# A change to a kernel

A Trainium2 kernel in Tile. Each change is traced through the code before it is run; then its result is given, and at the end why.

## The inputs

From the reference program:

~~~python
D_MODEL = 1024
BATCH = 1
SEQ = 1024
DEPTH = 1
N_META = 16
D_CONV = D_MODEL
CONV_WIDTH = 31
N_HEADS = 8
HEAD_DIM = 128
N_KV_HEADS = 2
N_IDX_HEADS = 8
IDX_DIM = 64
TOPK_MAX = 256
D_FF = 2816
FFN_CONV_WIDTH = 3
ROPE_THETA = 10000.0
Q_BLOCK = 128
EPS = 1e-6
META_BONUS = 1e30
COLS = (
    2 * D_CONV,
    N_HEADS * HEAD_DIM,
    N_KV_HEADS * HEAD_DIM,
    N_KV_HEADS * HEAD_DIM,
    N_IDX_HEADS * IDX_DIM,
    IDX_DIM,
    N_IDX_HEADS,
    2 * D_MODEL,
)
D_IN_PROJ = sum(COLS)
kernel_name = "hybrid_conformer_dsa_gated_block"
_drawn_inputs = setup_inputs
def setup_inputs(seed: int = 0) -> dict:
    key = jax.random.key(seed)
    ks = jax.random.split(key, 20)
    f32 = jnp.float32
    def nrm(k, shape, scale):
        return jax.random.normal(k, shape, f32) * scale
    def gain(k, shape):
        return 1.0 + 0.05 * jax.random.normal(k, shape, f32)
    return {
        "x": jax.random.normal(ks[0], (BATCH, SEQ, D_MODEL), f32),
        "meta_tokens": nrm(ks[1], (N_META, D_MODEL), 1.0),
        "mix_norm_g": gain(ks[2], (DEPTH, D_MODEL)),
        "w_in": nrm(ks[3], (DEPTH, D_MODEL, D_IN_PROJ), D_MODEL ** -0.5),
        "conv_ln_g": gain(ks[4], (DEPTH, D_CONV)),
        "conv_ln_b": nrm(ks[5], (DEPTH, D_CONV), 0.01),
        "conv_dw_w": nrm(ks[6], (DEPTH, CONV_WIDTH, D_CONV), CONV_WIDTH ** -0.5),
        "conv_dw_b": nrm(ks[7], (DEPTH, D_CONV), 0.01),
        "conv_pw_out": nrm(ks[8], (DEPTH, D_CONV, D_MODEL), D_CONV ** -0.5),
        "attn_w_o": nrm(ks[9], (DEPTH, N_HEADS * HEAD_DIM, D_MODEL), (N_HEADS * HEAD_DIM) ** -0.5),
        "w_merge_out": nrm(ks[10], (DEPTH, D_MODEL, D_MODEL), D_MODEL ** -0.5),
        "ffn_norm_g": gain(ks[11], (DEPTH, D_MODEL)),
        "ffn_up": nrm(ks[12], (DEPTH, D_MODEL, 2 * D_FF), D_MODEL ** -0.5),
        "ffn_dw_w": nrm(ks[13], (DEPTH, FFN_CONV_WIDTH, 2 * D_FF), FFN_CONV_WIDTH ** -0.5),
        "ffn_dw_b": nrm(ks[14], (DEPTH, 2 * D_FF), 0.01),
        "ffn_down": nrm(ks[15], (DEPTH, D_FF, D_MODEL), D_FF ** -0.5),
        "final_norm_g": gain(ks[16], (D_MODEL,)),
    }
def setup_inputs(seed=0):
    import zlib
    import numpy as np
    out = dict(_drawn_inputs(seed))
    spreads = {}
    factors = {'conv_ln_g': 2.789, 'conv_ln_b': 8.0, 'conv_dw_b': 8.0, 'ffn_dw_b': 8.0}
    for name, (base, spread) in spreads.items():
        noise = np.random.default_rng([zlib.crc32(name.encode()), seed]).standard_normal(out[name].shape)
        drawn = base * np.exp(spread * noise) if base else spread * noise
        out[name] = __import__('jax').numpy.asarray(drawn.astype(out[name].dtype))
    for name, factor in factors.items():
        out[name] = (out[name] * factor).astype(out[name].dtype)
    return out
~~~

## The kernel

This version passes the check below. Parts that the changes do not touch are left out, as marked.

~~~python
import math
from contextlib import ExitStack
import numpy as np
import concourse.bass as bass
import concourse.tile as tile
from concourse import mybir
from concourse._compat import with_exitstack
from concourse.masks import make_identity
F32 = mybir.dt.float32
F32R = mybir.dt.float32r
I32 = mybir.dt.int32
BF16 = mybir.dt.bfloat16
AF = mybir.ActivationFunctionType
ALU = mybir.AluOpType
PSUM = bass.MemoryType.PSUM
DRAM = bass.MemoryType.DRAM
P = 128
D = 1024
KT = D // P
SEQ = 1024
NMETA = 16
L = SEQ + NMETA
PAD = 4
LC = L + PAD
NCH = 3
CW = LC // NCH
M0 = PAD + NMETA
Q0 = M0 - 2
LQ = LC - Q0
QW = LQ // NCH
NH, NG, HD = 8, 2, 128
IH, ID = 8, 64
NB = SEQ // P
# ... lines 34 to 40 stand in the diff
MBIG = -1.0e30
META_BONUS = 1.0e30
ISC = 1.0 / math.sqrt(HD)
def _key_chunks(n):
    k = -(-n // 512)
    w = -(-n // k)
    w += w % 2
    out, c = [], 0
    while c < n:
        out.append((c, min(w, n - c)))
        c += w
    return out
V_MG, V_LG, V_LB, V_DB, V_FG, V_OG = (8 * i for i in range(6))
V_DW = 48
V_FW = V_DW + KT * CONVW
V_FB = V_FW + 2 * FT * 3
# ... lines 57 to 83 stand in the diff
        wlist.append((src, nk))
        return len(wlist) - 1
    def wload(i):
        src, nk = wlist[i]
        raw = base.tile([P, KT * P], F32, tag="wr", bufs=3, name=f"wr{i}")
        nc.sync.dma_start(raw[:, :nk * P], src)
        wh = base.tile([P, KT * P], F32R, tag="wh", bufs=2, name=f"wh{i}")
        wl = base.tile([P, KT * P], F32R, tag="wl", bufs=2, name=f"wl{i}")
        act.copy(wh[:, :nk * P], raw[:, :nk * P])
        pool.tensor_tensor(wl[:, :nk * P], raw[:, :nk * P], f(wh)[:, :nk * P], op=ALU.subtract)
        wdone[i] = (wh, wl)
    LOOK = 1
    def wget(i):
# ... lines 97 to 103 stand in the diff
    others = [("k", g, w_k[g]) for g in range(NG)] + [("q", h, w_q[h]) for h in range(NH)] \
        + [("g", i, w_gate[i]) for i in range(16)]
# ... lines 106 to 129 stand in the diff
                              start=(k == 0 and pi == 0), stop=(k == nk - 1 and pi == 2))
    def c3(ap, w):
# ... lines 132 to 193 stand in the diff
                pe.matmul(ps[:m, :WV], lhsT=hx[k][:, c0:c0 + m], rhs=wx[k // 4][:, ws],
                          start=(k == 0 and pi == 0), stop=(k == KT - 1 and pi == 2))
        if b == 0:
            act.copy(vm, ps[:M0, :NG * HD])
        else:
# ... lines 199 to 218 stand in the diff
    act.copy(kxh[:, :LC], kx[:, :LC])
    dve.tensor_tensor(kxl[:, :LC], kx[:, :LC], f(kxh)[:, :LC], op=ALU.subtract)
    sc = [None] + [sp.tile([P, M0 + P * (j + 1)], F32, name=f"sc{j}") for j in range(1, NB)]
    for j in range(1, NB):
# ... lines 223 to 248 stand in the diff
                        dve.tensor_scalar(dst, r[:, :n], wq[:, j, h:h + 1], None, op0=ALU.mult)
                    else:
                        dve.scalar_tensor_tensor(dst, r[:, :n], wq[:, j, h:h + 1], dst, op0=ALU.mult, op1=ALU.add)
# ... lines 252 to 257 stand in the diff
    kneed, kstat = kk_t[:, :NJ], kk_t[:, NJ:]
    u = base.tile([P, NJ], I32, name="u")
    cand = base.tile([P, NJ], I32, name="cand")
    xn = base.tile([P, NJ], I32, name="xn")
    nthr = base.tile([P, NJ], I32, name="nthr")
    cond = base.tile([P, NJ], I32, name="cond")
# ... lines 264 to 269 stand in the diff
        for j in range(1, NB):
            n = P * (j + 1) + NMETA
            junk = sp.tile([P, LC], BF16, tag="junk", bufs=1, name=f"jk{it}_{j}")
            act.activation(junk[:, :n], sc[j][:, PAD:PAD + n], AF.Sign, bias=nthr.bitcast(F32)[:, j - 1:j],
                           accum_out=cnt[:, j - 1:j])
    def topk_search():
        pool.memset(nthr, 0)
# ... lines 277 to 296 stand in the diff
            dve.tensor_tensor(nthr, src, xn, op=ALU.bitwise_xor)
            dve.tensor_scalar(thr, nthr, -(2 ** 31), None, op0=ALU.bitwise_xor)
            tf = thr.bitcast(F32)
            for j in range(1, NB):
                n = P * (j + 1) + NMETA
                junk = sp.tile([P, LC], BF16, tag="junk", bufs=1, name=f"jkc{step}_{j}")
                dve.tensor_scalar(junk[:, :n], sc[j][:, PAD:PAD + n], tf[:, j - 1:j], 0.0,
                                  op0=(ALU.is_ge if step == 0 else ALU.is_gt), op1=ALU.add,
                                  accum_out=(cnt if step == 0 else gcnt)[:, j - 1:j])
            if step == 0:
                dve.tensor_tensor(cond, cnt, kneed, op=ALU.is_ge)
                dve.copy_predicated(u, cond, cand)
            yield
        dve.tensor_tensor(cnt, kneed, gcnt, op=ALU.subtract)
# ... lines 311 to 318 stand in the diff
            dve.tensor_scalar(cum[:, :n], sc[j], tf[:, j - 1:j], MBIG, op0=ALU.is_lt, op1=ALU.mult)
            dve.scalar_tensor_tensor(sc[j], eq[:, :n], MBIG, cum[:, :n], op0=ALU.mult, op1=ALU.add)
            yield
    c128, s128 = ft("c128"), ft("s128")
    nc.sync.dma_start(c128[:, :LC], tab128[0])
    nc.sync.dma_start(s128[:, :LC], tab128[1])
# ... lines 325 to 331 stand in the diff
        for w in range(1, CONVW):
            dve.scalar_tensor_tensor(acc[:, :LQ], g[:, w:w + LQ], dwh[:, i * CONVW + w:i * CONVW + w + 1],
# ... lines 334 to 346 stand in the diff
            next(tk, None)
# ... lines 348 to 424 stand in the diff
    nc.sync.dma_start(mty, mask_tiny)
    kh, kl, vh, vl = [], [], [], []
# ... lines 427 to 447 stand in the diff
        dve.tensor_tensor_reduce(pt_, lg[:NH, :M0], mty, 1.0, NEG, op0=ALU.add, op1=ALU.max, accum_out=mx[:, 0:1])
        dve.tensor_scalar(mx[:, 1:2], mx[:, 0:1], -ISC, None, op0=ALU.mult)
# ... lines 450 to 478 stand in the diff
            msk = m0t if j == 0 else sc[j]
# ... lines 480 to 486 stand in the diff
                                         (NEG if ci == 0 else sm[:, ci - 1:ci]), op0=ALU.add, op1=ALU.max,
                                         accum_out=sm[:, ci:ci + 1])
            nch = len(chunks)
# ... lines 490 to 496 stand in the diff
        pts = st[h, p]
        nkb = 2 * p + 2
# ... lines 499 to 506 stand in the diff
        dve.tensor_tensor(mt[:, 1, :], tp[:M0, :2 * P], f(mt)[:, 0, :], op=ALU.subtract)
        for e in range(2):
# ... lines 509 to 515 stand in the diff
                def dst(t):
                    return t[:, :4 * 2 * P].rearrange("p (b q) -> p b q", q=2 * P)[:, :n, e * P:(e + 1) * P]
                src = tp[:, :n * P].rearrange("p (b q) -> p b q", q=P)
                act.copy(dst(th_[gi]), src)
                dve.tensor_tensor(dst(tl_[gi]), src, dst(f(th_[gi])), op=ALU.subtract)
        st[h, p] = (th_, tl_, mt)
    def att_pv(h, p):
# ... lines 523 to 529 stand in the diff
        for kb in range(nkb):
            q0 = P if kb == nkb - 1 else 0
            rs_ = slice((kb % 4) * 2 * P + q0, (kb % 4 + 1) * 2 * P)
            vs = slice(kb * P, (kb + 1) * P)
            for pi, (vv, tt) in enumerate(((vh, th_), (vl, th_), (vh, tl_))):
                pe.matmul(ov[:, q0:2 * P], lhsT=vv[g][:, vs], rhs=tt[kb // 4][:, rs_], start=False,
# ... lines 536 to 542 stand in the diff
            if p == 1 and h + 1 < NH:
                load_q(h + 1)
            att_logits(h, p)
        if 1 <= n <= len(steps):
# ... lines 547 to 647 stand in the diff
def _chan(a):
    c = a.shape[-1]
    return np.moveaxis(a, -1, 0).reshape((c // P, P) + a.shape[:-1]).swapaxes(0, 1).reshape(P, -1)
def _rope_tables(half):
    inv = (10000.0 ** (-np.arange(half, dtype=np.float64) / half)).astype(np.float32)
    pos = np.arange(-PAD, L, dtype=np.float32)
    ang = inv[:, None] * pos[None, :]
    c, s = np.cos(ang), np.sin(ang)
    rep = P // (2 * half)
    return np.ascontiguousarray(np.stack([np.tile(np.concatenate([c, c]), (rep, 1)),
                                          np.tile(np.concatenate([-s, s]), (rep, 1))]).astype(np.float32))
def layout(inputs):
    g = {k: np.asarray(v) for k, v in inputs.items()}
    stream = np.concatenate([np.zeros((PAD, D), np.float32), g["meta_tokens"], g["x"][0]], axis=0)
    a = {}
    a["xT"] = np.ascontiguousarray(stream.T.reshape(KT, P, LC).transpose(1, 0, 2))
# ... lines 664 to 670 left out
    u, q, k, v, qi, ki, wi, gt = (w[:, o[i]:o[i + 1]] for i in range(8))
# ... lines 672 to 675 left out
    a["w_pw"], a["w_o"], a["w_merge"] = (_tiles(g[n][0]) for n in ("conv_pw_out", "attn_w_o", "w_merge_out"))
    a["w_up"] = _tiles(g["ffn_up"][0][:, order])
    a["w_down"] = _tiles(g["ffn_down"][0])
# ... lines 679 to 703 left out
~~~

## The check

Each version is built for the chip and then run in the instruction-level simulator with its race detector on. The run must end, and the outputs must be finite and agree with the reference within bounds. A version can fail by a data race, a semaphore race, a deadlock, NaN or inf, wrong values, a read of memory that it has not written, or a refusal by the build. The simulator fills memory that was never written with NaN and refuses most reads of bytes that still belong to an earlier tile. Tile gives a tile its slot at its first write; tiles of one tag take their slots in the order in which the code first writes them, while other ready work may be reordered; a deadlock over slots is found when the kernel is built.

## Change 1, to the kernel above

~~~diff
--- before.py
+++ after.py
@@ -34,7 +34,7 @@
 CONVW = 31
 DFF = 2816
 FT = DFF // P
-FGROUPS = [5, 5, 4, 4, 4]
+FGROUPS = [5, 5, 5, 4, 3]
 TOPK = 256
 EPS = 1e-6
 NEG = -3.0e38
@@ -57,27 +57,23 @@
 NVEC = V_FB + 2 * FT
 @with_exitstack
 def body(ctx: ExitStack, tc: tile.TileContext, xT, vecs, w_idx, w_vw, w_conv, w_k, w_q, w_gate,
-         w_pw, w_o, w_merge, w_up, w_down, tab128, tab64, topk_rows, mask0, mask_tiny, out, dbg=None):
+         w_pw, w_o, w_merge, w_up, w_down, tab128, tab64, topk_rows, mask0, mask_tiny, out):
     nc = tc.nc
     dve, act, pool, pe = nc.vector, nc.scalar, nc.gpsimd, nc.tensor
     def f(t):
         return t.bitcast(F32)
+    def urgent():
+        return tc.high_priority(offset=600)
     base = ctx.enter_context(tc.tile_pool(name="base", bufs=1))
     dram = ctx.enter_context(tc.tile_pool(name="dram", bufs=1, space=DRAM))
-    NF = 35
+    psp = ctx.enter_context(tc.tile_pool(name="psp", bufs=1, space=PSUM))
+    PS = psp.tile([P, 8, 512], F32, name="PS")
+    NF = 31
     FW = LC + 12
-    def ft(name, dtype=F32, shape=None):
-        return base.tile(shape or [P, FW], dtype, tag="F", bufs=NF, name=name)
-    vec = base.tile([P, NVEC], F32, name="vec")
-    nc.sync.dma_start(vec, vecs)
-    ident = base.tile([P, P], F32, name="ident")
-    make_identity(nc, ident)
-    ones = base.tile([P, P], F32, name="ones")
-    pool.memset(ones, 1.0)
-    dwh = base.tile([P, KT * CONVW], F32, name="dwh")
-    dve.tensor_scalar(dwh, vec[:, V_DW:V_DW + KT * CONVW], 0.5, None, op0=ALU.mult)
-    def vcol(i):
-        return vec[:, i:i + 1]
+    def ft(name, dtype=F32):
+        return base.tile([P, FW], dtype, tag="F", bufs=NF, name=name)
+    def tmp(name, dtype=F32):
+        return base.tile([P, FW], dtype, tag="T", bufs=4, name=name)
     wlist = []
     wdone = {}
     def wadd(src, nk):
@@ -97,7 +93,7 @@
         for j in range(i, min(i + LOOK + 1, len(wlist))):
             if j not in wdone:
                 wload(j)
-        return wdone[i]
+        return wdone.pop(i) if i in wdone else None
     ix_kidx = wadd(w_idx[4], KT)
     ix_qidx = [wadd(w_idx[i], KT) for i in range(4)]
     units = []
@@ -106,24 +102,29 @@
     oi = 0
     for i in range(KT):
         units.append(("conv", i, (wadd(w_conv[2 * i + 1], KT), wadd(w_conv[2 * i], KT))))
-        n = 4 if i >= KT - 2 else 3
+        n = 2 if i < KT - 1 else len(others)
         for o in others[oi:oi + n]:
             units.append((o[0], o[1], wadd(o[2], KT)))
         oi += n
-    assert oi == len(others)
     ix_pw = [wadd(w_pw[m], KT) for m in range(KT)]
     ix_wo = [wadd(w_o[m], KT) for m in range(KT)]
     ix_mg = [wadd(w_merge[m], KT) for m in range(KT)]
     ix_up, ix_dn = [], []
     t0 = 0
-    for n in FGROUPS:
-        ix_up += [wadd(w_up[i], KT) for i in range(2 * t0, 2 * (t0 + n))]
-        ix_dn.append([wadd(w_down[m][:, t0:t0 + n, :], n) for m in range(KT)])
+    for gi, n in enumerate(FGROUPS):
+        ups = [wadd(w_up[i], KT) for i in range(2 * t0, 2 * (t0 + n))]
+        if gi > 0:
+            last = ix_dn[-1]
+            wlist.insert(last[0], wlist.pop(ups[0]))
+            ups[0], ix_dn[-1] = last[0], [i + 1 for i in last]
+        ix_up += ups
+        if gi < len(FGROUPS) - 1:
+            ix_dn.append([wadd(w_down[m][:, t0:t0 + n, :], n) for m in range(KT)])
         t0 += n
-    def mm(ps, w, rh, rl, nk, cols):
+    def mm(ps, w, rh, rl, nk, cols, woff=0):
         wh, wl = w
         for k in range(nk):
-            sl = slice(k * P, (k + 1) * P)
+            sl = slice(woff + k * P, woff + (k + 1) * P)
             for pi, (ww, rr) in enumerate(((wh, rh), (wh, rl), (wl, rh))):
                 for ci, (c0, n) in enumerate(cols):
                     pe.matmul(ps[:, ci, :n], lhsT=ww[:, sl], rhs=rr[k][:, c0:c0 + n],
@@ -132,62 +133,92 @@
         return ap.rearrange("p (c n) -> p c n", n=w)
     LCOLS = [(CW * i, CW) for i in range(NCH)]
     QCOLS = [(QW * i, QW) for i in range(NCH)]
-    d_q = [dram.tile([P, LC], F32, name=f"dq{h}") for h in range(NH)]
+    LQCOLS = [(Q0 + QW * i, QW) for i in range(NCH)]
+    d_q = [dram.tile([P, LQ], F32, name=f"dq{h}") for h in range(NH)]
     d_th = [dram.tile([P, LQ], F32, name=f"dth{i}") for i in range(16)]
     d_za = [dram.tile([P, LQ], F32, name=f"dza{i}") for i in range(KT)]
-    ps0 = tc.tile_pool(name="ps0", bufs=2, space=PSUM)
-    pp = ps0.__enter__()
-    def psm(name, pl=None):
-        return (pl or pp).tile([P, NCH, 512], F32, tag="mm", bufs=2, name=name)
-    def pss(name):
-        return pp.tile([P, 512], F32, tag="s", bufs=2, name=name)
-    def rstd_from(ssum, n, name):
-        v = ft(name + "v")[:, :n]
-        r = ft(name + "r")[:, :n]
-        t = ft(name + "t")[:, :n]
-        dve.tensor_scalar(v, ssum, 1.0 / D, EPS, op0=ALU.mult, op1=ALU.add)
+    turn = {"mm": 0, "s": 0}
+    def psm():
+        turn["mm"] ^= 1
+        return PS[:, 3 * turn["mm"]:3 * turn["mm"] + 3, :]
+    def bank(key, banks):
+        i = turn.get(key, 0)
+        turn[key] = i + 1
+        return PS[:, banks[i % len(banks)], :]
+    xs = [ft(f"x{k}") for k in range(KT)]
+    vec = base.tile([P, NVEC], F32, name="vec")
+    WV = NG * HD + IH
+    wvr = [tmp(f"wvr{i}") for i in range(2)]
+    for c in range(NCH):
+        cs = slice(c * CW, (c + 1) * CW)
+        for k in range(KT):
+            nc.sync.dma_start(xs[k][:, cs], xT[:, k, cs])
+        if c == 0:
+            nc.sync.dma_start(vec, vecs)
+            for i in range(2):
+                nc.sync.dma_start(wvr[i][:, :4 * WV], w_vw[:, 4 * i:4 * i + 4, :])
+    ident = base.tile([P, P], F32, name="ident")
+    make_identity(nc, ident)
+    ones = base.tile([P, 1], F32, name="ones")
+    pool.memset(ones, 1.0)
+    def vcol(i):
+        return vec[:, i:i + 1]
+    def stat_mm(dst, src, c0, w, nb):
+        for b in range(nb):
+            pe.matmul(dst[:w, b:b + 1], lhsT=src[:, c0 + b * w:c0 + (b + 1) * w], rhs=ones, start=True, stop=True)
+    def rstd_small(src, w, n, name):
+        v = base.tile([P, 9], F32, tag="stv", bufs=2, name=name + "v")[:w, :n]
+        r = base.tile([P, 9], F32, tag="str", bufs=2, name=name + "r")[:w, :n]
+        t = base.tile([P, 9], F32, tag="stt", bufs=2, name=name + "t")[:w, :n]
+        dve.tensor_scalar(v, src[:w, :n], 1.0 / D, EPS, op0=ALU.mult, op1=ALU.add)
         act.activation(t, v, AF.Sqrt)
         dve.reciprocal(r, t)
-        dve.tensor_tensor(t, r, r, op=ALU.mult)
-        dve.tensor_tensor(t, t, v, op=ALU.mult)
-        dve.tensor_scalar(t, t, -0.5, 1.5, op0=ALU.mult, op1=ALU.add)
-        dve.tensor_tensor(r, r, t, op=ALU.mult)
+        dve.tensor_tensor(t, r, v, op=ALU.mult)
+        dve.scalar_tensor_tensor(t, t, -0.5, r, op0=ALU.mult, op1=ALU.mult)
+        dve.scalar_tensor_tensor(r, t, 1.5, r, op0=ALU.add, op1=ALU.mult)
         return r
+    def bcast_mm(dst, small, w, b0, nb):
+        for b in range(nb):
+            pe.matmul(dst[:, b * w:(b + 1) * w], lhsT=small[:, b0 + b:b0 + b + 1].to_broadcast([w, P]),
+                      rhs=ident[:w, :w], start=True, stop=True)
     hh = [ft(f"hh{k}", F32R) for k in range(KT)]
     hl = [ft(f"hl{k}", F32R) for k in range(KT)]
-    xs = [ft(f"x{k}") for k in range(KT)]
+    BW = CW // 3
+    sc_pool = tc.tile_pool(name="sc", bufs=1)
+    sp = sc_pool.__enter__()
     for c in range(NCH):
         cs = slice(c * CW, (c + 1) * CW)
-        ssum = pss(f"ssum{c}")
+        acc = tmp(f"acc{c}")
+        act.activation(acc[:, :CW], xs[0][:, cs], AF.Square)
+        for k in range(1, KT):
+            sq = sp.tile([P, 512], F32, tag="r", bufs=3, name=f"sq{c}_{k}")
+            act.activation(sq[:, :CW], xs[k][:, cs], AF.Square)
+            dve.tensor_tensor(acc[:, :CW], acc[:, :CW], sq[:, :CW], op=ALU.add)
+        stat_mm(PS[:, 0, :], acc, 0, BW, 3)
+        r = rstd_small(PS[:, 0, :], BW, 3, f"n1_{c}")
+        bcast_mm(PS[:, 1 + c, :], r, BW, 0, 3)
         for k in range(KT):
-            nc.sync.dma_start(xs[k][:, cs], xT[:, k, cs])
-            sq = ft(f"sq{c}_{k}")
-            act.activation(sq[:, :CW], xs[k][:, cs], AF.Square)
-            pe.matmul(ssum[:, :CW], lhsT=ones, rhs=sq[:, :CW], start=(k == 0), stop=(k == KT - 1))
-        rs = rstd_from(ssum[:, :CW], CW, f"n1_{c}")
-        for k in range(KT):
-            dve.scalar_tensor_tensor(xs[k][:, cs], xs[k][:, cs], vcol(V_MG + k), rs, op0=ALU.mult, op1=ALU.mult)
+            dve.scalar_tensor_tensor(xs[k][:, cs], xs[k][:, cs], vcol(V_MG + k), PS[:, 1 + c, :CW], op0=ALU.mult, op1=ALU.mult)
             act.copy(hh[k][:, cs], xs[k][:, cs])
-            pool.tensor_tensor(hl[k][:, cs], xs[k][:, cs], f(hh[k])[:, cs], op=ALU.subtract)
+            (dve if c == 0 and k % 2 else pool).tensor_tensor(hl[k][:, cs], xs[k][:, cs], f(hh[k])[:, cs], op=ALU.subtract)
+        if c == 0:
+            wvh, wvl = [], []
+            for i in range(2):
+                th, tl = ft(f"wvh{i}", F32R), ft(f"wvl{i}", F32R)
+                with urgent():
+                    act.copy(th[:, :4 * WV], wvr[i][:, :4 * WV])
+                    pool.tensor_tensor(tl[:, :4 * WV], wvr[i][:, :4 * WV], f(th)[:, :4 * WV], op=ALU.subtract)
+                wvh.append(th)
+                wvl.append(tl)
     del xs
-    sc_pool = tc.tile_pool(name="sc", bufs=1)
-    sp = sc_pool.__enter__()
+    dwh = base.tile([P, KT * CONVW], F32, name="dwh")
+    dve.tensor_scalar(dwh, vec[:, V_DW:V_DW + KT * CONVW], 0.5, None, op0=ALU.mult)
     vf = [ft(f"vf{g}") for g in range(NG)]
     vm = base.tile([M0, NG * HD], F32, name="vm")
     wq = base.tile([P, NB, IH], F32, name="wq")
-    WV = NG * HD + IH
-    wvh, wvl = [], []
-    for i in range(2):
-        raw = ft(f"wvr{i}")
-        nc.sync.dma_start(raw[:, :4 * WV], w_vw[:, 4 * i:4 * i + 4, :])
-        th, tl = ft(f"wvh{i}", F32R), ft(f"wvl{i}", F32R)
-        act.copy(th[:, :4 * WV], raw[:, :4 * WV])
-        pool.tensor_tensor(tl[:, :4 * WV], raw[:, :4 * WV], f(th)[:, :4 * WV], op=ALU.subtract)
-        wvh.append(th)
-        wvl.append(tl)
     for b in range(NB + 1):
         c0, m = (0, M0) if b == 0 else (M0 + P * (b - 1), P)
-        ps = pss(f"psv{b}")
+        ps = bank("v", (4, 5, 6, 7))
         for k in range(KT):
             ws = slice((k % 4) * WV, (k % 4 + 1) * WV)
             for pi, (hx, wx) in enumerate(((hh, wvh), (hl, wvh), (hh, wvl))):
@@ -199,20 +230,23 @@
             for g in range(NG):
                 act.copy(vf[g][:, (b - 1) * P:b * P], ps[:, g * HD:(g + 1) * HD])
             dve.tensor_scalar(wq[:, b - 1, :], ps[:, NG * HD:WV], IH ** -0.5, None, op0=ALU.mult)
+    del wvh, wvl
     c64, s64 = ft("c64"), ft("s64")
     nc.sync.dma_start(c64[:, :LC], tab64[0])
     nc.sync.dma_start(s64[:, :LC], tab64[1])
-    def rope(ps, ct, st, half, name):
-        sw = ft(name + "s")
-        t = ft(name + "t")
-        for b in range(0, P, 2 * half):
-            act.copy(c3(sw[b:b + half, :LC], CW), ps[b + half:b + 2 * half, :, :CW])
-            act.copy(c3(sw[b + half:b + 2 * half, :LC], CW), ps[b:b + half, :, :CW])
-        dve.tensor_tensor(c3(t[:, :LC], CW), ps[:, :, :CW], c3(ct[:, :LC], CW), op=ALU.mult)
-        pool.tensor_tensor(sw[:, :LC], sw[:, :LC], st[:, :LC], op=ALU.mult)
-        dve.tensor_tensor(t[:, :LC], t[:, :LC], sw[:, :LC], op=ALU.add)
+    def rope(ps, ct, st, half, name, c0=0, w=CW, nch=NCH, keep=False):
+        n = w * nch
+        sw = tmp(name + "s")
+        t = ft(name + "t") if keep else tmp(name + "t")
+        with urgent():
+            for b in range(0, P, 2 * half):
+                act.copy(c3(sw[b:b + half, :n], w), ps[b + half:b + 2 * half, :nch, :w])
+                act.copy(c3(sw[b + half:b + 2 * half, :n], w), ps[b:b + half, :nch, :w])
+            dve.tensor_tensor(c3(t[:, :n], w), ps[:, :nch, :w], c3(ct[:, c0:c0 + n], w), op=ALU.mult)
+            pool.tensor_tensor(sw[:, :n], sw[:, :n], st[:, c0:c0 + n], op=ALU.mult)
+            dve.tensor_tensor(t[:, :n], t[:, :n], sw[:, :n], op=ALU.add)
         return t
-    ps = psm("pskidx")
+    ps = PS[:, 0:3, :]
     mm(ps, wget(ix_kidx), hh, hl, KT, LCOLS)
     kx = rope(ps, c64, s64, 32, "kx")
     kxh, kxl = ft("kxh", F32R), ft("kxl", F32R)
@@ -223,26 +257,27 @@
         pool.memset(sc[j][:, 0:PAD], NEG)
         pool.memset(sc[j][:, PAD:M0], META_BONUS)
     QX = M0 + P
+    XW = (LC - QX) // 2
     for i in range(4):
-        ps = psm(f"psqx{i}")
-        mm(ps, wget(ix_qidx[i]), hh, hl, KT, LCOLS)
-        qx = rope(ps, c64, s64, 32, f"qx{i}")
+        ps = PS[:, 3:5, :] if i % 2 == 0 else PS[:, 0:2, :]
+        mm(ps, wget(ix_qidx[i]), hh, hl, KT, [(QX, XW), (QX + XW, XW)])
+        qx = rope(ps, c64, s64, 32, f"qx{i}", c0=QX, w=XW, nch=2)
         qs = [ft(f"qs{i}_{e}", F32R) for e in range(2)]
+        NX = 2 * XW
         for e in range(2):
             a, b = e * 64, (1 - e) * 64
-            act.copy(qs[e][a:a + 64, QX:LC], qx[a:a + 64, QX:LC])
-            dve.tensor_tensor(qs[e][b:b + 64, QX:LC], qx[a:a + 64, QX:LC], f(qs[e])[a:a + 64, QX:LC],
-                              op=ALU.subtract)
+            act.copy(qs[e][a:a + 64, :NX], qx[a:a + 64, :NX])
+            dve.tensor_tensor(qs[e][b:b + 64, :NX], qx[a:a + 64, :NX], f(qs[e])[a:a + 64, :NX], op=ALU.subtract)
         for e in range(2):
             h = 2 * i + e
             for j in range(1, NB):
-                qc = slice(M0 + P * j, M0 + P * (j + 1))
+                qc = slice(P * (j - 1), P * j)
                 for (c0, n) in _key_chunks(P * (j + 1)):
-                    pd = pss(f"pd{h}_{j}_{c0}")
+                    pd = bank("dots", (2, 5, 6, 7))
                     for pi, kk in enumerate((kxh, kxl)):
                         pe.matmul(pd[:, :n], lhsT=qs[e][:, qc], rhs=kk[:, M0 + c0:M0 + c0 + n],
                                   start=(pi == 0), stop=(pi == 1))
-                    r = sp.tile([P, 512], F32, tag="r", bufs=2, name=f"r{h}_{j}_{c0}")
+                    r = sp.tile([P, 512], F32, tag="r", bufs=3, name=f"r{h}_{j}_{c0}")
                     act.activation(r[:, :n], pd[:, :n], AF.Relu, scale=ID ** -0.5)
                     dst = sc[j][:, M0 + c0:M0 + c0 + n]
                     if h == 0:
@@ -252,6 +287,7 @@
     for j in range(1, NB):
         dg = sc[j][:, M0 + P * j:M0 + P * (j + 1)]
         pool.affine_select(dg, dg, pattern=[[-1, P]], compare_op=ALU.is_ge, fill=NEG, base=0, channel_multiplier=1)
+    del c64, s64, kx, kxh, kxl, qs
     NJ = NB - 1
     kk_t = base.tile([P, 2 * NJ], F32, name="kk_t")
     nc.sync.dma_start(kk_t, topk_rows)
@@ -264,6 +300,9 @@
     cnt = base.tile([P, NJ], F32, name="cnt")
     cst = base.tile([P, 2 * NJ], I32, name="cst")
     gcnt = base.tile([P, NJ], F32, name="gcnt")
+    thr = base.tile([P, NJ], I32, name="thr")
+    one = base.tile([P, NJ], I32, name="one")
+    pool.memset(one, 1)
     pool.memset(cst[:, :NJ], -(2 ** 31))
     pool.memset(cst[:, NJ:], 0)
     def stat_counts(it):
@@ -277,20 +316,20 @@
         pool.memset(u, 0)
         pool.memset(xn, 0x7fffffff)
         stat_counts(31)
-        dve.tensor_tensor(cond, cnt, kstat, op=ALU.is_ge)
-        dve.copy_predicated(u, cond, cst[:, :NJ])
-        dve.copy_predicated(xn, cond, cst[:, NJ:])
+        with urgent():
+            dve.tensor_tensor(cond, cnt, kstat, op=ALU.is_ge)
+            dve.copy_predicated(u, cond, cst[:, :NJ])
+            dve.copy_predicated(xn, cond, cst[:, NJ:])
         yield
         for b in range(30, -1, -1):
-            dve.tensor_scalar(cand, u, 1 << b, None, op0=ALU.bitwise_or)
-            dve.tensor_tensor(nthr, cand, xn, op=ALU.bitwise_xor)
+            with urgent():
+                dve.tensor_scalar(cand, u, 1 << b, None, op0=ALU.bitwise_or)
+                dve.tensor_tensor(nthr, cand, xn, op=ALU.bitwise_xor)
             stat_counts(b)
-            dve.tensor_tensor(cond, cnt, kstat, op=ALU.is_ge)
-            dve.copy_predicated(u, cond, cand)
+            with urgent():
+                dve.tensor_tensor(cond, cnt, kstat, op=ALU.is_ge)
+                dve.copy_predicated(u, cond, cand)
             yield
-        thr = base.tile([P, NJ], I32, name="thr")
-        one = base.tile([P, NJ], I32, name="one")
-        pool.memset(one, 1)
         dve.tensor_tensor(cand, u, one, op=ALU.add)
         for step in range(2):
             src = cand if step == 0 else u
@@ -311,8 +350,8 @@
         tf = thr.bitcast(F32)
         for j in range(1, NB):
             n = M0 + P * (j + 1)
-            eq = ft(f"eq{j}")
-            cum = ft(f"cum{j}")
+            eq = tmp(f"eq{j}")
+            cum = tmp(f"cum{j}")
             dve.tensor_scalar(eq[:, :n], sc[j], tf[:, j - 1:j], None, op0=ALU.is_equal)
             dve.tensor_tensor_scan(cum[:, :n], eq[:, :n], eq[:, :n], 0.0, op0=ALU.add, op1=ALU.bypass)
             dve.scalar_tensor_tensor(eq[:, :n], cum[:, :n], cnt[:, j - 1:j], eq[:, :n], op0=ALU.is_gt, op1=ALU.mult)
@@ -325,7 +364,8 @@
     kf = [None] * NG
     qt = base.tile([P, NH * 2], F32, name="qt")
     cout = [None] * KT
-    csum = [None]
+    sh, sl = [None] * KT, [None] * KT
+    SW = LQ // 9
     def conv_taps(i, g):
         acc = ft(f"co{i}")
         act.activation(acc[:, :LQ], g[:, 0:LQ], AF.Identity, scale=dwh[:, i * CONVW:i * CONVW + 1], bias=vcol(V_DB + i))
@@ -334,13 +374,54 @@
                                      acc[:, :LQ], op0=ALU.mult, op1=ALU.add)
             yield
         cout[i] = acc
-    taps = []
+    def layer_norm():
+        s = tmp("lnsum")
+        pool.tensor_tensor(s[:, :LQ], cout[0][:, :LQ], cout[1][:, :LQ], op=ALU.add)
+        for k in range(2, KT):
+            pool.tensor_tensor(s[:, :LQ], s[:, :LQ], cout[k][:, :LQ], op=ALU.add)
+        sb = bank("s", (6, 7))
+        stat_mm(sb, s, 0, SW, 9)
+        mean = base.tile([P, 9], F32, name="lnmean")
+        dve.tensor_scalar(mean[:SW], sb[:SW, :9], 1.0 / D, None, op0=ALU.mult)
+        mb = tmp("lnmb")
+        for c in range(NCH):
+            sb = bank("s", (6, 7))
+            bcast_mm(sb, mean[:SW], SW, 3 * c, 3)
+            act.copy(mb[:, c * QW:(c + 1) * QW], sb[:, :QW])
+        yield
+        s = tmp("lnsq")
+        for k in range(KT):
+            dve.tensor_tensor(cout[k][:, :LQ], cout[k][:, :LQ], mb[:, :LQ], op=ALU.subtract)
+            sq = s if k == 0 else tmp(f"lnsq{k}")
+            act.activation(sq[:, :LQ], cout[k][:, :LQ], AF.Square)
+            if k:
+                pool.tensor_tensor(s[:, :LQ], s[:, :LQ], sq[:, :LQ], op=ALU.add)
+            yield
+        sb = bank("s", (6, 7))
+        stat_mm(sb, s, 0, SW, 9)
+        r = rstd_small(sb, SW, 9, "ln")
+        rb = tmp("lnrb")
+        for c in range(NCH):
+            sb = bank("s", (6, 7))
+            bcast_mm(sb, r, SW, 3 * c, 3)
+            act.copy(rb[:, c * QW:(c + 1) * QW], sb[:, :QW])
+        yield
+        for k in range(KT):
+            dve.tensor_tensor(cout[k][:, :LQ], cout[k][:, :LQ], rb[:, :LQ], op=ALU.mult)
+            act.activation(cout[k][:, :LQ], cout[k][:, :LQ], AF.Silu, scale=vcol(V_LG + k), bias=vcol(V_LB + k))
+            yield
+    def split_swish(k):
+        sh[k], sl[k] = ft(f"sh{k}", F32R), ft(f"sl{k}", F32R)
+        act.copy(sh[k][:, :LQ], cout[k][:, :LQ])
+        dve.tensor_tensor(sl[k][:, :LQ], cout[k][:, :LQ], f(sh[k])[:, :LQ], op=ALU.subtract)
+        cout[k] = None
+    tasks = []
     tk = topk_search()
-    def background(ntap, ntk):
-        for _ in range(ntap):
-            while taps:
-                if next(taps[0], "end") == "end":
-                    taps.pop(0)
+    def background(n, ntk):
+        for _ in range(n):
+            while tasks:
+                if next(tasks[0], "end") == "end":
+                    tasks.pop(0)
                     continue
                 break
         for _ in range(ntk):
@@ -348,77 +429,52 @@
     GOFF = CONVW - 1 - Q0
     for kind, i, w in units:
         if kind == "conv":
-            ps = psm(f"psg{i}")
+            ps = psm()
             mm(ps, wget(w[0]), hh, hl, KT, LCOLS)
-            th = ft(f"th{i}")
-            act.activation(c3(th[:, :LC], CW), ps[:, :, :CW], AF.Tanh, scale=0.5)
-            background(7, 1)
-            ps = psm(f"psa{i}")
+            th = tmp(f"th{i}")
+            with urgent():
+                act.activation(c3(th[:, :LC], CW), ps[:, :, :CW], AF.Tanh, scale=0.5)
+            background(8, 1)
+            ps = psm()
             mm(ps, wget(w[1]), hh, hl, KT, LCOLS)
             g = ft(f"g{i}")
             pool.memset(g[:, 0:GOFF], 0.0)
-            dve.scalar_tensor_tensor(c3(g[:, GOFF:GOFF + LC], CW), c3(th[:, :LC], CW), 1.0, ps[:, :, :CW],
-                                     op0=ALU.add, op1=ALU.mult)
-            taps.append(conv_taps(i, g))
+            with urgent():
+                dve.scalar_tensor_tensor(c3(g[:, GOFF:GOFF + LC], CW), c3(th[:, :LC], CW), 1.0, ps[:, :, :CW],
+                                         op0=ALU.add, op1=ALU.mult)
+            tasks.append(conv_taps(i, g))
+            if i == KT - 1:
+                tasks.append(layer_norm())
         else:
-            ps = psm(f"ps{kind}{i}")
-            mm(ps, wget(w), hh, hl, KT, LCOLS)
+            ps = psm()
             if kind == "g":
-                th = ft(f"gt{i}")
-                act.activation(c3(th[:, :LC], CW), ps[:, :, :CW], AF.Tanh, scale=0.5)
-                nc.sync.dma_start(d_th[i], th[:, Q0:LC])
+                mm(ps, wget(w), hh, hl, KT, LQCOLS)
+                th = tmp(f"gt{i}")
+                with urgent():
+                    act.activation(c3(th[:, :LQ], QW), ps[:, :, :QW], AF.Tanh, scale=0.5)
+                nc.sync.dma_start(d_th[i], th[:, :LQ])
+            elif kind == "k":
+                mm(ps, wget(w), hh, hl, KT, LCOLS)
+                kf[i] = rope(ps, c128, s128, 64, f"kr{i}", keep=True)
             else:
-                t = rope(ps, c128, s128, 64, f"{kind}r{i}")
-                if kind == "k":
-                    kf[i] = t
-                else:
-                    act.copy(qt[:, 2 * i:2 * i + 2], t[:, Q0:M0])
-                    nc.sync.dma_start(d_q[i], t[:, :LC])
-        background(7, 1)
+                mm(ps, wget(w), hh, hl, KT, LQCOLS)
+                t = rope(ps, c128, s128, 64, f"qr{i}", c0=Q0, w=QW)
+                act.copy(qt[:, 2 * i:2 * i + 2], t[:, :2])
+                nc.sync.dma_start(d_q[i], t[:, :LQ])
+        background(8, 1)
     background(10 ** 4, 10 ** 3)
-    del hh, hl
-    def psum3(name, src, n):
-        ps = psm(name)
-        w = n // NCH
-        for k in range(KT):
-            for ci in range(NCH):
-                pe.matmul(ps[:, ci, :w], lhsT=ones, rhs=src[k][:, ci * w:(ci + 1) * w],
-                          start=(k == 0), stop=(k == KT - 1))
-        return ps
-    ps = psum3("lnm", cout, LQ)
-    mean = ft("mean")
-    dve.tensor_scalar(c3(mean[:, :LQ], QW), ps[:, :, :QW], 1.0 / D, None, op0=ALU.mult)
-    sqs = []
     for k in range(KT):
-        dve.tensor_tensor(cout[k][:, :LQ], cout[k][:, :LQ], mean[:, :LQ], op=ALU.subtract)
-        sq = ft(f"lsq{k}")
-        act.activation(sq[:, :LQ], cout[k][:, :LQ], AF.Square)
-        sqs.append(sq)
-    ps = psum3("lnv", sqs, LQ)
-    sv = ft("lnsv")
-    act.copy(c3(sv[:, :LQ], QW), ps[:, :, :QW])
-    rs = rstd_from(sv[:, :LQ], LQ, "ln")
-    sh, sl = [], []
-    for k in range(KT):
-        dve.tensor_tensor(cout[k][:, :LQ], cout[k][:, :LQ], rs, op=ALU.mult)
-        act.activation(cout[k][:, :LQ], cout[k][:, :LQ], AF.Silu, scale=vcol(V_LG + k), bias=vcol(V_LB + k))
-        h_, l_ = ft(f"sh{k}", F32R), ft(f"sl{k}", F32R)
-        act.copy(h_[:, :LQ], cout[k][:, :LQ])
-        dve.tensor_tensor(l_[:, :LQ], cout[k][:, :LQ], f(h_)[:, :LQ], op=ALU.subtract)
-        sh.append(h_)
-        sl.append(l_)
+        split_swish(k)
+    del hh, hl, c128, s128
     for m in range(KT):
-        tha = ft(f"tha{m}")
+        tha = tmp(f"tha{m}")
         nc.sync.dma_start(tha[:, :LQ], d_th[m])
-        ps = psm(f"pspw{m}")
+        ps = psm()
         mm(ps, wget(ix_pw[m]), sh, sl, KT, QCOLS)
-        za = ft(f"za{m}")
+        za = tmp(f"za{m}")
         dve.scalar_tensor_tensor(c3(za[:, :LQ], QW), c3(tha[:, :LQ], QW), 1.0, ps[:, :, :QW], op0=ALU.add, op1=ALU.mult)
         nc.sync.dma_start(d_za[m], za[:, :LQ])
-    del cout, sh, sl, sqs
-    ps0.__exit__(None, None, None)
-    ps1 = tc.tile_pool(name="ps1", bufs=1, space=PSUM)
-    pa = ps1.__enter__()
+    del cout, sh, sl
     m0t = base.tile([P, M0 + P], F32, name="m0t")
     nc.sync.dma_start(m0t, mask0)
     mty = base.tile([NH, M0], F32, name="mty")
@@ -427,21 +483,31 @@
     vmh = base.tile([M0, NG * HD], F32R, name="vmh")
     vml = base.tile([M0, NG * HD], F32R, name="vml")
     act.copy(vmh, vm)
-    dve.tensor_tensor(vml, vm, f(vmh), op=ALU.subtract)
+    pool.tensor_tensor(vml, vm, f(vmh), op=ALU.subtract)
     for g in range(NG):
         a, b = ft(f"kh{g}", F32R), ft(f"kl{g}", F32R)
         act.copy(a[:, :LC], kf[g][:, :LC])
-        dve.tensor_tensor(b[:, :LC], kf[g][:, :LC], f(a)[:, :LC], op=ALU.subtract)
+        pool.tensor_tensor(b[:, :LC], kf[g][:, :LC], f(a)[:, :LC], op=ALU.subtract)
         kh.append(a)
         kl.append(b)
         a, b = ft(f"vh{g}", F32R), ft(f"vl{g}", F32R)
         act.copy(a[:, :SEQ], vf[g][:, :SEQ])
-        dve.tensor_tensor(b[:, :SEQ], vf[g][:, :SEQ], f(a)[:, :SEQ], op=ALU.subtract)
+        pool.tensor_tensor(b[:, :SEQ], vf[g][:, :SEQ], f(a)[:, :SEQ], op=ALU.subtract)
         vh.append(a)
         vl.append(b)
+    qhl = {}
+    def load_q(h):
+        qr = tmp(f"qld{h}")
+        nc.sync.dma_start(qr[:, :LQ], d_q[h])
+        a, b = ft(f"qh{h}", F32R), ft(f"ql{h}", F32R)
+        act.copy(a[:, :LQ], qr[:, :LQ])
+        pool.tensor_tensor(b[:, :LQ], qr[:, :LQ], f(a)[:, :LQ], op=ALU.subtract)
+        qhl[h] = (a, b)
+    load_q(0)
     o_raw = [ft(f"o{h}") for h in range(NH)]
+    LGB, TPB, OVB = (0, 1, 2), (3, 4, 5), (6, 7)
     for g in range(NG):
-        lg = pa.tile([P, 512], F32, tag="lg", bufs=3, name=f"lgt{g}")
+        lg = bank("lg", LGB)
         pe.matmul(lg[:NH, :M0], lhsT=qt[:, g * NH:(g + 1) * NH], rhs=kf[g][:, 0:M0], start=True, stop=True)
         pt_ = base.tile([NH, M0], F32, tag="ptiny", name=f"ptiny{g}")
         mx = base.tile([NH, 4], F32, tag="mtiny", name=f"mtiny{g}")
@@ -450,29 +516,22 @@
         act.activation(pt_, pt_, AF.Exp, bias=mx[:, 1:2], scale=ISC, accum_out=mx[:, 2:3])
         dve.reciprocal(mx[:, 3:4], mx[:, 2:3])
         dve.tensor_scalar(pt_, pt_, mx[:, 3:4], None, op0=ALU.mult)
-        tp = pa.tile([P, 512], F32, tag="tp", bufs=3, name=f"tpt{g}")
+        tp = bank("tp", TPB)
         pe.transpose(tp[:M0, :NH], pt_, ident[:NH, :NH])
         pts = base.tile([M0, NH], F32, tag="pts", name=f"pts{g}")
         act.copy(pts, tp[:M0, :NH])
-        ov = pa.tile([P, 512], F32, tag="ov", bufs=2, name=f"ovt{g}")
+        ov = bank("ov", OVB)
         pe.matmul(ov[:, :NH], lhsT=vm[:, g * HD:(g + 1) * HD], rhs=pts, start=True, stop=True)
         for r in range(4):
             act.copy(o_raw[4 * g + r][:, 0:2], ov[:, 2 * r:2 * r + 2])
-    qhl = {}
-    def load_q(h):
-        qr = ft(f"qr{h}")
-        nc.sync.dma_start(qr[:, :LC], d_q[h])
-        a, b = ft(f"qh{h}", F32R), ft(f"ql{h}", F32R)
-        act.copy(a[:, M0:LC], qr[:, M0:LC])
-        pool.tensor_tensor(b[:, M0:LC], qr[:, M0:LC], f(a)[:, M0:LC], op=ALU.subtract)
-        qhl[h] = (a, b)
+    del kf, vf
     st = {}
     def att_logits(h, p):
         g = h // 4
         qh, ql = qhl[h]
         res = []
         for j in (2 * p, 2 * p + 1):
-            qc = slice(M0 + P * j, M0 + P * (j + 1))
+            qc = slice(2 + P * j, 2 + P * (j + 1))
             n_all = M0 + P * (j + 1)
             pt_ = ft(f"p{h}_{j}")
             sm = base.tile([P, 8], F32, tag="sm", bufs=6, name=f"sm{h}_{j}")
@@ -480,7 +539,7 @@
             chunks = _key_chunks(n_all)
             for ci, (c0, n) in enumerate(chunks):
                 nn = max(n, 256)
-                lg = pa.tile([P, 512], F32, tag="lg", bufs=3, name=f"lg{h}_{j}_{ci}")
+                lg = bank("lg", LGB)
                 for pi, (qq, kk) in enumerate(((qh, kh), (ql, kh), (qh, kl))):
                     pe.matmul(lg[:, :nn], lhsT=qq[:, qc], rhs=kk[g][:, c0:c0 + nn], start=(pi == 0), stop=(pi == 2))
                 dve.tensor_tensor_reduce(pt_[:, c0:c0 + n], lg[:, :n], msk[:, c0:c0 + n], 1.0,
@@ -490,7 +549,7 @@
             dve.tensor_scalar(sm[:, 4:5], sm[:, nch - 1:nch], -ISC, None, op0=ALU.mult)
             act.activation(pt_[:, :n_all], pt_[:, :n_all], AF.Exp, bias=sm[:, 4:5], scale=ISC, accum_out=sm[:, 5:6])
             dve.reciprocal(sm[:, 6:7], sm[:, 5:6])
-            dve.tensor_scalar(pt_[:, :n_all], pt_[:, :n_all], sm[:, 6:7], None, op0=ALU.mult)
+            pool.tensor_scalar(pt_[:, :n_all], pt_[:, :n_all], sm[:, 6:7], None, op0=ALU.mult)
             res.append(pt_)
         st[h, p] = res
     def att_transpose(h, p):
@@ -499,8 +558,8 @@
         ng = -(-nkb // 4)
         th_ = [ft(f"pth{h}_{p}_{i}", F32R) for i in range(ng)]
         tl_ = [ft(f"ptl{h}_{p}_{i}", F32R) for i in range(ng)]
-        mt = sp.tile([M0, 2, 2 * P], F32R, tag="r", bufs=2, name=f"ptm{h}_{p}")
-        tp = pa.tile([P, 512], F32, tag="tp", bufs=3, name=f"tpm{h}_{p}")
+        mt = sp.tile([M0, 2, 2 * P], F32R, tag="r", bufs=3, name=f"ptm{h}_{p}")
+        tp = bank("tp", TPB)
         for e in range(2):
             pe.transpose(tp[:M0, e * P:(e + 1) * P], pts[e][:, 0:M0], ident)
         act.copy(mt[:, 0, :], tp[:M0, :2 * P])
@@ -509,7 +568,7 @@
             j = 2 * p + e
             for gi in range(ng):
                 n = min(4, j + 1 - 4 * gi)
-                tp = pa.tile([P, 512], F32, tag="tp", bufs=3, name=f"tp{h}_{j}_{gi}")
+                tp = bank("tp", TPB)
                 for b in range(n):
                     c0 = M0 + P * (4 * gi + b)
                     pe.transpose(tp[:, b * P:(b + 1) * P], pts[e][:, c0:c0 + P], ident)
@@ -523,7 +582,7 @@
         g = h // 4
         th_, tl_, mt = st.pop((h, p))
         nkb = 2 * p + 2
-        ov = pa.tile([P, 512], F32, tag="ov", bufs=2, name=f"ov{h}_{p}")
+        ov = bank("ov", OVB)
         gs = slice(g * HD, (g + 1) * HD)
         for pi, (vv, e) in enumerate(((vmh, 0), (vml, 0), (vmh, 1))):
             pe.matmul(ov[:, :2 * P], lhsT=vv[:, gs], rhs=mt[:, e, :], start=(pi == 0), stop=False)
@@ -536,7 +595,6 @@
                           stop=(kb == nkb - 1 and pi == 2))
         act.copy(o_raw[h][:, 2 + 2 * P * p:2 + 2 * P * (p + 1)], ov[:, :2 * P])
     steps = [(h, p) for h in range(NH) for p in range(NB // 2)]
-    load_q(0)
     for n in range(len(steps) + 2):
         if n < len(steps):
             h, p = steps[n]
@@ -547,101 +605,147 @@
             att_transpose(*steps[n - 1])
         if n >= 2:
             att_pv(*steps[n - 2])
-    ps1.__exit__(None, None, None)
     sc_pool.__exit__(None, None, None)
-    ps2 = tc.tile_pool(name="ps2", bufs=2, space=PSUM)
-    pp = ps2.__enter__()
+    del kh, kl, vh, vl
     oh, ol = [], []
     for h in range(NH):
         a, b = ft(f"oh{h}", F32R), ft(f"ol{h}", F32R)
         act.copy(a[:, :LQ], o_raw[h][:, :LQ])
         dve.tensor_tensor(b[:, :LQ], o_raw[h][:, :LQ], f(a)[:, :LQ], op=ALU.subtract)
+        o_raw[h] = None
         oh.append(a)
         ol.append(b)
-    del o_raw, kh, kl, vh, vl, kf, vf
+    f2 = ctx.enter_context(tc.tile_pool(name="f2", bufs=1))
+    def ft2(name, dtype=F32):
+        return f2.tile([P, FW], dtype, tag="F2", bufs=5, name=name)
     zh, zl = [], []
     for m in range(KT):
-        thb, za = ft(f"thb{m}"), ft(f"zar{m}")
+        thb, za = tmp(f"thb{m}"), tmp(f"zar{m}")
         nc.sync.dma_start(thb[:, :LQ], d_th[KT + m])
         nc.sync.dma_start(za[:, :LQ], d_za[m])
-        ps = psm(f"pswo{m}", pp)
+        ps = psm()
         mm(ps, wget(ix_wo[m]), oh, ol, KT, QCOLS)
         dve.scalar_tensor_tensor(c3(thb[:, :LQ], QW), c3(thb[:, :LQ], QW), 1.0, ps[:, :, :QW], op0=ALU.add, op1=ALU.mult)
         dve.tensor_tensor(za[:, :LQ], za[:, :LQ], thb[:, :LQ], op=ALU.add)
-        a, b = ft(f"zh{m}", F32R), ft(f"zl{m}", F32R)
+        a, b = (ft2 if m == 7 else ft)(f"zh{m}", F32R), (ft2 if m == 7 else ft)(f"zl{m}", F32R)
         act.copy(a[:, :LQ], za[:, :LQ])
         dve.tensor_tensor(b[:, :LQ], za[:, :LQ], f(a)[:, :LQ], op=ALU.subtract)
         zh.append(a)
         zl.append(b)
-    x2, sqs = [], []
+    del oh, ol
+    x2, gh, gl = [], [], []
+    s2 = ft2("fnsum")
     for m in range(KT):
         x = ft(f"xr{m}")
         nc.sync.dma_start(x[:, :LQ], xT[:, m, Q0:LC])
-        ps = psm(f"psmg{m}", pp)
+        ps = psm()
         mm(ps, wget(ix_mg[m]), zh, zl, KT, QCOLS)
         dve.scalar_tensor_tensor(c3(x[:, :LQ], QW), ps[:, :, :QW], 0.5, c3(x[:, :LQ], QW), op0=ALU.mult, op1=ALU.add)
         x2.append(x)
-    del oh, ol, zh, zl
-    f2 = ctx.enter_context(tc.tile_pool(name="f2", bufs=1))
-    def psum3b(name, src, n):
-        ps = psm(name, pp)
-        w = n // NCH
-        for k in range(KT):
-            sq = ft(f"{name}q{k}")
-            act.activation(sq[:, :n], src[k][:, :n], AF.Square)
-            for ci in range(NCH):
-                pe.matmul(ps[:, ci, :w], lhsT=ones, rhs=sq[:, ci * w:(ci + 1) * w],
-                          start=(k == 0), stop=(k == KT - 1))
-        sv = ft(name + "sv")
-        act.copy(c3(sv[:, :n], w), ps[:, :, :w])
-        return rstd_from(sv[:, :n], n, name)
-    rs = psum3b("fn", x2, LQ)
-    gh, gl = [], []
-    for k in range(KT):
-        a, b = ft(f"h2h{k}", F32R), ft(f"h2l{k}", F32R)
-        t = ft(f"h2{k}")
-        pool.memset(t[:, 0:2], 0.0)
-        dve.scalar_tensor_tensor(t[:, 2:2 + LQ], x2[k][:, :LQ], vcol(V_FG + k), rs, op0=ALU.mult, op1=ALU.mult)
-        act.copy(a[:, :2 + LQ], t[:, :2 + LQ])
-        pool.tensor_tensor(b[:, :2 + LQ], t[:, :2 + LQ], f(a)[:, :2 + LQ], op=ALU.subtract)
+        a, b = ft(f"h2h{m}", F32R), ft(f"h2l{m}", F32R)
+        z = tmp(f"sq2_{m}") if m else s2
+        pool.memset(f(a)[:, 0:2], 0.0)
+        pool.memset(f(b)[:, 0:2], 0.0)
+        act.activation(a[:, 2:2 + LQ], x[:, :LQ], AF.Copy, scale=vcol(V_FG + m))
+        dve.scalar_tensor_tensor(b[:, 2:2 + LQ], x[:, :LQ], vcol(V_FG + m), f(a)[:, 2:2 + LQ], op0=ALU.mult, op1=ALU.subtract)
+        act.activation(z[:, :LQ], x[:, :LQ], AF.Square)
+        if m:
+            (pool if m < KT - 1 else dve).tensor_tensor(s2[:, :LQ], s2[:, :LQ], z[:, :LQ], op=ALU.add)
         gh.append(a)
         gl.append(b)
-    UCOLS = [(QW * i, QW + 2) for i in range(NCH)]
+    del zh, zl
+    UW = QW + 2
+    rx = ft2("rx")
+    rxv = c3(rx[:, :NCH * UW], UW)
+    def ffn_rstd():
+        sb = bank("s", (6, 7))
+        stat_mm(sb, s2, 0, SW, 9)
+        r = rstd_small(sb, SW, 9, "fn")
+        pool.memset(rxv[:, 0, 0:2], 0.0)
+        for c in range(NCH):
+            sb = bank("s", (6, 7))
+            bcast_mm(sb, r, SW, 3 * c, 3)
+            act.copy(rxv[:, c, 2:UW], sb[:, :QW])
+            if c + 1 < NCH:
+                act.copy(rxv[:, c + 1, 0:2], sb[:, QW - 2:QW])
+    UCOLS = [(QW * i, UW) for i in range(NCH)]
     def fconv(i, name):
-        ps = psm(name, pp)
+        ps = psm()
         mm(ps, wget(ix_up[i]), gh, gl, KT, UCOLS)
-        t = ft(name + "t")
-        tv = c3(t[:, :LQ], QW)
+        if i == 0:
+            ffn_rstd()
+        uu, t = tmp(name + "u"), tmp(name + "t")
+        uv, tv = c3(uu[:, :NCH * UW], UW), c3(t[:, :LQ], QW)
         wc = V_FW + 3 * i
-        act.activation(tv, ps[:, :, 0:QW], AF.Identity, scale=vcol(wc), bias=vcol(V_FB + i))
+        dve.tensor_tensor(uv, ps[:, :, :UW], rxv, op=ALU.mult)
+        act.activation(tv, uv[:, :, 0:QW], AF.Identity, scale=vcol(wc), bias=vcol(V_FB + i))
         for w in (1, 2):
-            dve.scalar_tensor_tensor(tv, ps[:, :, w:w + QW], vcol(wc + w), tv, op0=ALU.mult, op1=ALU.add)
+            dve.scalar_tensor_tensor(tv, uv[:, :, w:w + QW], vcol(wc + w), tv, op0=ALU.mult, op1=ALU.add)
         return t
+    def up_a(i):
+        a = fconv(2 * i, f"ua{i}")
+        s = ft(f"us{i}")
+        act.activation(s[:, :LQ], a[:, :LQ], AF.Silu)
+        return s
+    def split_rows(i, s, b):
+        hi, lo = ft2(f"uh{i}", F32R), ft(f"ul{i}", F32R)
+        dve.tensor_tensor(s[:, :LQ], s[:, :LQ], b[:, :LQ], op=ALU.mult)
+        act.copy(hi[:, :LQ], s[:, :LQ])
+        pool.tensor_tensor(lo[:, :LQ], s[:, :LQ], f(hi)[:, :LQ], op=ALU.subtract)
+        return hi, lo
     t0 = 0
+    a_next = None
     for gi, n in enumerate(FGROUPS):
         uh, ul = [], []
         for i in range(t0, t0 + n):
-            a = fconv(2 * i, f"ua{i}")
-            act.activation(a[:, :LQ], a[:, :LQ], AF.Silu)
+            s = a_next if a_next is not None else up_a(i)
+            a_next = None
             b = fconv(2 * i + 1, f"ub{i}")
-            dve.tensor_tensor(a[:, :LQ], a[:, :LQ], b[:, :LQ], op=ALU.mult)
-            hi = f2.tile([P, FW], F32R, tag="F2", bufs=5, name=f"uh{i}")
-            lo = ft(f"ul{i}", F32R)
-            act.copy(hi[:, :LQ], a[:, :LQ])
-            pool.tensor_tensor(lo[:, :LQ], a[:, :LQ], f(hi)[:, :LQ], op=ALU.subtract)
+            hi, lo = split_rows(i, s, b)
             uh.append(hi)
             ul.append(lo)
+        t0 += n
+        if gi < len(FGROUPS) - 1:
+            a_next = up_a(t0)
+            for m in range(KT):
+                ps = psm()
+                mm(ps, wget(ix_dn[gi][m]), uh, ul, n, QCOLS)
+                dve.tensor_tensor(c3(x2[m][:, :LQ], QW), ps[:, :, :QW], c3(x2[m][:, :LQ], QW), op=ALU.add)
+    n = FGROUPS[-1]
+    t0 = FT - n
+    wd = []
+    for m0 in range(0, KT, 2):
+        raw = base.tile([P, KT * P], F32, tag="wr", bufs=3, name=f"wdr{m0}")
+        wh, wl = ft(f"wdh{m0}", F32R), ft(f"wdl{m0}", F32R)
+        for e in range(2):
+            nc.sync.dma_start(raw[:, e * n * P:(e + 1) * n * P], w_down[m0 + e][:, t0:t0 + n, :])
+        act.copy(wh[:, :2 * n * P], raw[:, :2 * n * P])
+        pool.tensor_tensor(wl[:, :2 * n * P], raw[:, :2 * n * P], f(wh)[:, :2 * n * P], op=ALU.subtract)
+        wd += [(wh, wl, 0), (wh, wl, n * P)]
+    for c in range(NCH):
+        cs = slice(c * QW, (c + 1) * QW)
+        s3 = None
         for m in range(KT):
-            ps = psm(f"psd{gi}_{m}", pp)
-            mm(ps, wget(ix_dn[gi][m]), uh, ul, n, QCOLS)
-            dve.tensor_tensor(c3(x2[m][:, :LQ], QW), ps[:, :, :QW], c3(x2[m][:, :LQ], QW), op=ALU.add)
-        t0 += n
-    rs = psum3b("on", x2, LQ)
-    for k in range(KT):
-        o = ft(f"out{k}")
-        dve.scalar_tensor_tensor(o[:, :SEQ], x2[k][:, 2:LQ], vcol(V_OG + k), rs[:, 2:LQ], op0=ALU.mult, op1=ALU.mult)
-        nc.sync.dma_start(out[:, k, :], o[:, :SEQ])
-    ps2.__exit__(None, None, None)
+            ps = bank("dn", (0, 1, 2, 3))
+            wh, wl, wo = wd[m]
+            mm(ps.rearrange("p (o n) -> p o n", o=1), (wh, wl), uh, ul, n, [(c * QW, QW)], wo)
+            dve.tensor_tensor(x2[m][:, cs], ps[:, :QW], x2[m][:, cs], op=ALU.add)
+            if m == 0:
+                s3 = sq = ft(f"osum{c}")
+            else:
+                sq = tmp(f"osq{c}_{m}")
+            act.activation(sq[:, :QW], x2[m][:, cs], AF.Square)
+            if m:
+                dve.tensor_tensor(s3[:, :QW], s3[:, :QW], sq[:, :QW], op=ALU.add)
+        sb = bank("s", (6, 7))
+        stat_mm(sb, s3, 0, SW, 3)
+        r = rstd_small(sb, SW, 3, f"on{c}")
+        sb = bank("s2", (4, 5))
+        bcast_mm(sb, r, SW, 0, 3)
+        a0 = 2 if c == 0 else 0
+        for m in range(KT):
+            dve.scalar_tensor_tensor(x2[m][:, cs], x2[m][:, cs], vcol(V_OG + m), sb[:, :QW], op0=ALU.mult, op1=ALU.mult)
+            nc.sync.dma_start(out[:, m, c * QW + a0 - 2:(c + 1) * QW - 2], x2[m][:, c * QW + a0:(c + 1) * QW])
 def _tiles(w):
     k, n = w.shape
     return np.ascontiguousarray(w.reshape(k // P, P, n // P, P).transpose(2, 1, 0, 3))
~~~

### Trace

1. Hunks in order.
- FGROUPS becomes [5, 5, 5, 4, 3], which sums to 22 = FT.
- `NF` goes from 35 to 31. A tag "T" with 4 slots appears (`tmp`). One PSUM tile `PS` [P, 8, 512] replaces the PSUM pools.
- `wget` pops its entry. `units` takes 2 others per conv and the rest at the last. `wlist` is reordered so that the first up tile of the next group precedes the down tiles. `mm` gains `woff`.
- `d_q` shrinks to LQ. `rope` gains `c0, w, nch, keep`. Norm statistics become [w, n] columns through `stat_mm`, `rstd_small` and `bcast_mm`.
- Indexer queries cover columns QX to LC only, and tag "r" has 3 slots.
- Layer norm becomes a generator, and attention queries are indexed from Q0.
- Pool "f2" with tag "F2", 5 slots, opens earlier and serves zh7, zl7, fnsum, rx and uh. The FFN norm is folded in after the up matmul. The last group's down weights go through F, and the output is written per column chunk.

2. Constants: LC = 1044, M0 = 20, Q0 = 18, LQ = 1026, CW = 348, QW = 342, SW = 114, BW = 116, FW = 1056 (4224 bytes).

3. Weight order. For gi > 0, `last` holds 8 consecutive indices and `ups[0] = last[-1] + 1`. The pop is evaluated first, then the insert at `last[0]`; the down entries move up by one and `[i + 1 for i in last]` follows. Use order is up tiles, `a_next`, then the eight downs, which matches. `wget(i)` loads i and i+1 and pops i, so no index is loaded twice, and two wh slots suffice.

4. Space. F is 31 × 4224 = 130944, T 16896, wr 12288, wh and wl 16384: 176512 together, the same as with 35 F slots before. The other base tiles, padded to 32 bytes: vec 1888, ident 512, ones 32, dwh 992, vm 1024, wq 256, kk_t 64, ten small search tiles 352, qt 64, m0t 608, mty 96, vmh and vml 2048, sm 192, tiny tiles 160, stv/str/stt 384, lnmean 64, which makes 185248. Pool sc: 18592 + 6144 + 2112 = 26848. Total 212096, against about 208 KiB as the Trainium skill's SBUF page gives it for usable space. It fits by about 700 bytes. f2 (21120) comes after sc closes.

5. Statistics and operands. `stat_mm` writes single-shot columns with start and stop, so clearing a bank's written bits costs nothing. `bcast_mm` multiplies a broadcast column by `ident[:w, :w]`, giving `small[j]` on all partitions; 3 × 116 = 348 columns fit a bank. The Newton step computes (1.5 − 0.5·v·r²)·r. Each vector instruction here takes one PSUM tensor, within the PSUM page's limit. GpSimd operands are all SBUF.

6. Indices. XW = (1044 − 148)/2 = 448; block j starts at P·(j−1), and j = 7 ends at 896. Attention uses 2 + P·j, which is M0 + P·j − Q0. The tiny queries `t[:, :2]` are columns 18 and 19. All agree. Dots use banks 2, 5, 6, 7 while the qx matmuls use 3, 4 or 0, 1.

7. F slots in the conv phase: hh and hl 16, vf 2, c128 and s128 2, kf 2, eight co, and g7: 31 of 31. Is an earlier g still alive at g7? Each conv unit gets 4 × 8 = 32 task steps against 30 taps, so g6 is fully read first. It fits exactly.

8. F slots in attention: kh, kl, vh, vl 8, o 8. At n = (h+1, 0): q 2, p tiles 4, pth and ptl 4 + 4, total 30. At n = (h, 3): q 4, p tiles 4, pth and ptl 4 + 2, total 30. Fits.

9. T slots. The worst mix is mb, lnsq, a square tile `lnsq{k}` and a gate tile `gt{i}`, which makes 4, the last two each consumed at once. No cycle appears.

10. F slots in merge. wo: oh and ol 16 plus seven z pairs 14 = 30. In the mg loop, 14 plus three tiles per m reaches 31 at h2h5, and h2l5 must wait for zh. Does that lock? The matmuls for m = 6 and 7 need only zh, zl, weights and banks already emptied by the m = 4 and m = 5 adds, since xr5 has a slot. They can run ahead, after which 14 slots return. This closes.

11. F slots in the FFN: x2 8, gh and gl 16, ul 5, us up to 2: 31. Fits with groups of five.

12. F2 slots, in first-write order: zh7, zl7, fnsum, rx, uh0, uh1, uh2, uh3, uh4. The tag is `tag="F2", bufs=5`. zh7 and zl7 end with the last mg matmul; fnsum ends at `stat_mm(sb, s2, 0, SW, 9)`. How long does rx live? `dve.tensor_tensor(uv, ps[:, :, :UW], rxv, op=ALU.mult)` is in every `fconv`, from i = 0 to i = 43, so rx stays through the last up tile.

13. Run group 0, n = 5. rx holds one slot and four remain. `split_rows` gives hi to uh0, uh1, uh2, uh3 through `act.copy(hi[:, :LQ], s[:, :LQ])`. At i = 4, uh4 needs a sixth slot. Who could free one? uh0 to uh3 are read by `mm(ps, wget(ix_dn[gi][m]), uh, ul, n, QCOLS)` for all of m = 0 to 7, and each m also reads `uh[4]` at k = 4. Only two psm bank sets exist, so m = 7's read of uh0 cannot come before earlier sums are finished and added into x2, and finishing needs uh4. So none of the four is released.

14. Can rx be released instead? Its last reader is fconv(43) in the last group. The later products need us tiles out of F, where ul0 to ul3, x2 and gh/gl stay held, and each us is released only once `split_rows` has copied it to an uh that is queued behind uh4. So fconv(43) cannot be reached. uh4 waits on uh0–uh3 or rx, and both wait on uh4. The old code had five uh and no rx in F2, which is why five slots were enough there.

15. Remaining places. The last group's wd tiles need 8 F slots after gh and gl go, and raw holds 768 of 1024 columns. Output chunks map 2..342 to 0..340, then 340..682 and 682..1024; correct.

16. Weighing: one certain fault, the F2 cycle at uh4 in the first FFN group, on every schedule. Numerics and space otherwise close. The forecast is that the slot scheduling reports a deadlock when the kernel is built.

Verdict before the run: it deadlocks (chance of passing: 4 in 100).

### Result

The version deadlocked.

~~~text
DeadlockException: Deadlock detected!
Tile uh4_11306 (needed by I-11309, InstTensorCopy from kernel.py::693) is waiting for a slot of tag 'F2' of pool 'f2' (bufs=5); all of that tag's slots are held by rx_10402, uh0_10606, uh1_10781, uh2_10956, uh3_11131.
Tile wh84_11451 (needed by I-11453, InstTensorCopy from kernel.py::88) is waiting for a slot of tag 'wh' of pool 'base' (bufs=2); all of that tag's slots are held by wh82_11313, wh83_11399.
Tile wr87_11605 (needed by I-11606, InstDMACopy from kernel.py::85) is waiting for a slot of tag 'wr' of pool 'base' (bufs=3); all of that tag's slots are held by wr84_11449, wr85_11501, wr86_11553.
If the tiles on a line above must be live at the same time, raise bufs= for their tag or give some of them another tag.
  line 803, in kernel: with tile.TileContext(nc) as tc:
~~~

## Trying a fix

Steps 13 and 14 found this fault: on the message's first line, uh4_11306 waits while rx_10402 and uh0 to uh3 hold the five F2 slots. The wh84 and wr87 lines likely only stall behind it. A repair must supply a sixth F2 slot.

~~~diff
--- before.py
+++ after.py
@@ -618,5 +618,5 @@
     f2 = ctx.enter_context(tc.tile_pool(name="f2", bufs=1))
     def ft2(name, dtype=F32):
-        return f2.tile([P, FW], dtype, tag="F2", bufs=5, name=name)
+        return f2.tile([P, FW], dtype, tag="F2", bufs=6, name=name)
     zh, zl = [], []
     for m in range(KT):
~~~

Six slots hold rx and the five uh of the largest group, so the down products can run and release uh. Pool f2 grows to 6 × 4224 = 25344 bytes, below the 26848 of the closed sc pool, so 185248 + 25344 = 210592 fits. F still peaks at 31. The last group, its wd tiles and the numerics never ran before, so a hidden fault there is the main risk; a pass is likely. Chance of passing: 80 in 100.

The patched version passed the check.

The pass confirms the F2 cycle and shows that no second fault lay behind it in this check; the patched version was not run on a chip. A sixth slot cures the fault for the check and adds no order. It gives up 4224 bytes per partition and no part of the change, leaving about 2,200 while f2 is open. The change's other hunks were not tested one by one. A sixth F2 slot is not the only possible repair, as the try has it: the message also offers another tag, and with `rx` under a tag of its own the five slots would again be left to the five uh. That was not run.

## Why change 1 failed

The deciding rule is that a slot returns only after its tile's last access, read or write: the printed `bufs` must cover every tile of a tag that has to be live at once. It rests on the check's account of slots and on the message. Before the change, only uh used F2, so a group of five fitted five slots; no rx was kept there, because the norm was applied before the up matmul.

On a chip. The build stops while the instructions are being ordered, so no program exists and nothing reaches a chip.

On a chip. The build stops while the instructions are being ordered, so no program exists and nothing reaches a chip.

The trace in hindsight. Steps 12 to 14 decided it and hold. The sums in step 4 recount to 212096 of about 208 KiB. The failing build itself settles the F2 cycle. The patched version, which differs in one line, passed, so for that run the doubts over space, weight order, T and F slots, numerics and output columns are settled too. Step 16 names no second fault, and the pass showed none.

To carry over. When a long-lived tile is put under a slot tag shared with a group of tiles that must all be live for one product, add its slot to the largest group size and compare with `bufs`, following its last reader through the loop.
